# A change to a kernel

A Trainium2 kernel in raw Bass. Each change is traced through the code before it is run; then its result is given, and at the end why.

## The inputs

From the reference program:

~~~python
D_MODEL = 1024
BATCH = 1
SEQ = 256
DEPTH = 2
HG_HEADS = 4
HG_W = D_MODEL // 4
HG_DK = HG_W // HG_HEADS
ML_HEADS = 4
ML_W = D_MODEL // 4
ML_DH = ML_W // ML_HEADS
FX_HEADS = 8
FX_W = D_MODEL // 2
FX_DH = FX_W // FX_HEADS
D_MIX = HG_W + ML_W + FX_W
SPLIT_SIZES = (HG_W, HG_W, HG_W, HG_W, ML_W, ML_W, ML_W, ML_HEADS, ML_HEADS, ML_W, FX_W, FX_W, FX_W, FX_HEADS)
D_IN = 4 * HG_W + 4 * ML_W + 2 * ML_HEADS + 3 * FX_W + FX_HEADS
CONV_K = 4
CHUNK = 64
Q_BLOCK = 128
D_FF = ((8 * D_MODEL // 3 + 127) // 128) * 128
N_EXPERTS = 8
TOP_K = 2
D_FF_EXPERT = 7 * D_MODEL // 2
EXPERT_BLOCK = 256
N_DENSE = (DEPTH + 1) // 2
N_MOE = DEPTH // 2
EPS = 1e-6
kernel_name = "hymba_style_hgrn2_mlstm_fox_moe"
_drawn_inputs = setup_inputs
def setup_inputs(seed: int = 0) -> dict:
    key = jax.random.key(seed)
    ks = jax.random.split(key, 24)
    f32 = jnp.float32
    def nrm(k, shape, scale):
        return jax.random.normal(k, shape, f32) * scale
    return {
        "x": nrm(ks[0], (BATCH, SEQ, D_MODEL), 1.0),
        "attn_norm": 1.0 + nrm(ks[1], (DEPTH, D_MODEL), 0.02),
        "w_in": nrm(ks[2], (DEPTH, D_MODEL, D_IN), D_MODEL ** -0.5),
        "hgrn_lb": nrm(ks[3], (DEPTH, HG_W), 0.5),
        "hgrn_norm": 1.0 + nrm(ks[4], (DEPTH, HG_W), 0.02),
        "mlstm_conv": nrm(ks[5], (DEPTH, CONV_K, 2 * ML_W), CONV_K ** -0.5),
        "mlstm_b_i": nrm(ks[6], (DEPTH, ML_HEADS), 0.1),
        "mlstm_b_f": jnp.linspace(3.0, 6.0, ML_HEADS, dtype=f32)[None, :] + nrm(ks[7], (DEPTH, ML_HEADS), 0.1),
        "mlstm_norm": 1.0 + nrm(ks[8], (DEPTH, ML_W), 0.02),
        "fox_b_f": jnp.linspace(1.0, 6.0, FX_HEADS, dtype=f32)[None, :] + nrm(ks[9], (DEPTH, FX_HEADS), 0.1),
        "w_out": nrm(ks[10], (DEPTH, D_MIX, D_MODEL), D_MIX ** -0.5),
        "ffn_norm": 1.0 + nrm(ks[11], (DEPTH, D_MODEL), 0.02),
        "dense_w_gate": nrm(ks[12], (N_DENSE, D_MODEL, D_FF), D_MODEL ** -0.5),
        "dense_w_up": nrm(ks[13], (N_DENSE, D_MODEL, D_FF), D_MODEL ** -0.5),
        "dense_w_down": nrm(ks[14], (N_DENSE, D_FF, D_MODEL), D_FF ** -0.5),
        "router": nrm(ks[15], (N_MOE, D_MODEL, N_EXPERTS), D_MODEL ** -0.5),
        "moe_w_gate": nrm(ks[16], (N_MOE, N_EXPERTS, D_MODEL, D_FF_EXPERT), D_MODEL ** -0.5),
        "moe_w_up": nrm(ks[17], (N_MOE, N_EXPERTS, D_MODEL, D_FF_EXPERT), D_MODEL ** -0.5),
        "moe_w_down": nrm(ks[18], (N_MOE, N_EXPERTS, D_FF_EXPERT, D_MODEL), D_FF_EXPERT ** -0.5),
        "final_norm": 1.0 + nrm(ks[19], (D_MODEL,), 0.02),
    }
def setup_inputs(seed=0):
    import zlib
    import numpy as np
    out = dict(_drawn_inputs(seed))
    spreads = {}
    factors = {'hgrn_norm': 7.991,
     'mlstm_b_i': 64.0,
     'mlstm_norm': 4.786,
     'final_norm': 22.561,
     'ffn_norm': 2.864}
    for name, (base, spread) in spreads.items():
        noise = np.random.default_rng([zlib.crc32(name.encode()), seed]).standard_normal(out[name].shape)
        drawn = base * np.exp(spread * noise) if base else spread * noise
        out[name] = __import__('jax').numpy.asarray(drawn.astype(out[name].dtype))
    for name, factor in factors.items():
        out[name] = (out[name] * factor).astype(out[name].dtype)
    return out
~~~

## The kernel

This version passes the check below. Parts that the changes do not touch are left out, as marked.

~~~python
from contextlib import ExitStack
import concourse.bass as bass
from concourse import mybir
P = 128
F32 = mybir.dt.float32
F32R = mybir.dt.float32r
I32 = mybir.dt.int32
ALU = mybir.AluOpType
ACT = mybir.ActivationFunctionType
AX = mybir.AxisListType
EPS = 1e-6
BIG = 1e30
BANK = 512
def kernel_body(nc, x, attn_norm, w_in, hgrn_lb, hgrn_norm, mlstm_conv, mlstm_b_i,
# ... lines 15 to 17 left out
    _, SEQ, D = x.shape
    DEPTH = w_in.shape[0]
    T = SEQ // P
    KD = D // P
    HW = hgrn_norm.shape[1]
    FW = D - 2 * HW
# ... lines 24 to 31 left out
    assert (T, KD, HW, FW, DEPTH, NE, CK) == (2, 8, 256, 512, 2, 8, 4)
# ... lines 33 to 39 left out
    FK0, FV0, FF0 = FQ0 + FW, FQ0 + 2 * FW, FQ0 + 3 * FW
    SLABS = [[(HF0, HW), (HQ0, HW)], [(MQ0, 2 * HW)], [(FQ0, FW)], [(FK0, FW)], [(FV0, FW)],
             [(MV0, HW), (MO0, HW)], [(HI0, 2 * HW)]]
# ... lines 43 to 48 stand in the diff
    MIX = 3
    DCH = [(c, min(BANK, DFF - c)) for c in range(0, DFF, BANK)]
    ECH = [(c, BANK) for c in range(0, FE, BANK)]
    MIX_UNITS = len(SLABS) + 2
    DENSE0 = MIX_UNITS
    unit_base = [0, MIX_UNITS + 3 * len(DCH)]
    UNITS = 2 * MIX_UNITS + 3 * len(DCH)
    slot_of = [u % MIX for u in range(MIX_UNITS)] + [u % RING for u in range(3 * len(DCH))] + \
        [u % MIX for u in range(MIX_UNITS)]
    turn_of = [slot_of[:u + 1].count(slot_of[u]) for u in range(UNITS)]
# ... lines 59 to 67 left out
    PIECE = SLOT // 2
# ... lines 69 to 71 left out
    LOADED = 32
# ... lines 73 to 75 left out
    with ExitStack() as ctx:
        def sb(name, shape, dt=F32):
            return ctx.enter_context(nc.sbuf_tensor(name, shape, dt))
        def sem(name):
            return ctx.enter_context(nc.semaphore(name))
        ps = [ctx.enter_context(nc.psum_tensor(f"bank{i}", [P, BANK], F32)) for i in range(8)]
# ... lines 82 to 87 left out
        def phase(which, name, shape, dt=F32):
            at = taken[which]
            n = 1
            for d in shape[1:]:
                n *= d
            taken[which] = at + (n + 7) // 8 * 8
            assert taken[which] <= SHARED, (which, name)
            return nc.alloc_sbuf_tensor_at(name, shape, dt, offset=shared + 4 * at)
        ring = phase("layers", "ring", [P, MIX * SLOT])
        winh = phase("layers", "winh", [P, 2, KD, SEQ], F32R)
        winl = phase("layers", "winl", [P, 2, KD, SEQ], F32R)
        hTh = phase("layers", "hTh", [P, KD, SEQ], F32R)
        hTl = phase("layers", "hTl", [P, KD, SEQ], F32R)
        assert taken["layers"] == RING * SLOT
        last_slot = phase("layers", "attention", [P, 4096])
# ... lines 103 to 111 left out
        HQ = phase("layers", "HQ", [P, 512])
        HK = phase("layers", "HK", [P, 512])
        LF = phase("layers", "LF", [P, 512])
        B = phase("layers", "B", [P, 512])
        DX = phase("layers", "DX", [P, 2, 512])
        QD = phase("layers", "QD", [P, 2, 512])
        KDk = phase("layers", "KDk", [P, 2, 512])
        SC = phase("layers", "SC", [P, 2, 4, P])
        SX = phase("layers", "SX", [P, 2, 2, P])
        HV = phase("layers", "HV", [P, T, HW])
        MC = phase("layers", "MC", [P, 4, SEQ])
        ER = phase("layers", "ER", [P, NH * 384])
        MR = ER[:, 0:4 * (SEQ + 3)].rearrange("p (c t) -> p c t", c=4)
# ... lines 125 to 131 stand in the diff
        MM = sb("MM", [P, 2 * P])
        LM = sb("LM", [P, 8, P])
# ... lines 134 to 137 left out
        GB = sb("GB", [P, DEPTH, 16])
        HNG = sb("HNG", [P, DEPTH, 2 * HW])
        WG = sb("WG", [P, DEPTH, KD, 16])
        RW = sb("RW", [P, KD, NE])
        LB = sb("LB", [P, 5, 2])
        LBT = sb("LBT", [P, 4, 2])
        st = sb("st", [P, 2 * DEPTH + 1, 2, T])
# ... lines 145 to 153 left out
        PCa = PC[:, 0:16].rearrange("p (l c) -> p l c", l=DEPTH)
        PCf = PC[:, 16:32].rearrange("p (l c) -> p l c", l=DEPTH)
        PCc = PC[:, 32:64].rearrange("p (l j c) -> p l j c", l=DEPTH, j=CK)
# ... lines 157 to 199 left out
        w_loaded = [sem(f"slot{i}_loaded") for i in range(RING)]
# ... lines 201 to 228 left out
        s_pp = sem("projection_half")
# ... lines 230 to 252 left out
        s_pv = sem("attn_out")
        s_fo = sem("attn_out_copied")
# ... lines 255 to 266 left out
        s_gr = sem("gate_activations")
        s_g2 = sem("gate_gain_steps")
# ... lines 269 to 275 stand in the diff
        s_ht = sem("dense_hidden")
        s_dd = sem("dense_down")
        s_hTh = sem("hT_high")
        s_hTl = sem("hT_low")
        s_wih = sem("projection_weights_high")
        s_wil = sem("projection_weights_low")
# ... lines 282 to 308 left out
        s_hl = sem("expert_hidden_low")
        s_yh = sem("expert_out_high")
# ... lines 311 to 317 stand in the diff
            return ap.rearrange("p (n m) -> p n m", m=2 ** k)
        def nth_piece(j, q):
# ... lines 320 to 328 stand in the diff
            views = []
            for r in range(3):
                at = slot_of[DENSE0 + 3 * c + r] * SLOT
                w = dring[:, at:at + KD * n]
                if r < 2:
                    views.append(w.rearrange("p (k n) -> p k n", k=KD)[:, :, b * P:(b + 1) * P])
# ... lines 335 to 338 left out
        NPAR = 16 * 5 * DEPTH
# ... lines 340 to 343 left out
        def _(sp):
            sp.dma_start(X[:, :, :], x[0].rearrange("(t p) d -> p t d", p=P)).then_inc(s_x, 16)
            sp.dma_start(PR[0:16, :], attn_norm.rearrange("l (c p) -> (l c) p", p=P)).then_inc(s_rows, 16)
            sp.dma_start(PR[16:32, :], ffn_norm.rearrange("l (c p) -> (l c) p", p=P)).then_inc(s_rows, 16)
            sp.dma_start(PR[32:64, :], mlstm_conv.rearrange("l j (c p) -> (l j c) p", p=P)).then_inc(s_rows, 16)
            sp.dma_start(PR[64:68, :], hgrn_lb.rearrange("l (c p) -> (l c) p", p=P)).then_inc(s_rows, 16)
            for l in range(DEPTH):
                for src, c0, n in ((mlstm_b_i, 0, NH), (mlstm_b_f, NH, NH), (fox_b_f, 2 * NH, NFH)):
                    sp.dma_start(GB[:, l, c0:c0 + n], src[l:l + 1, :].to_broadcast([P, n])).then_inc(s_par, 16)
                wi = w_in[l].rearrange("(k p) n -> p k n", p=P)
                sp.dma_start(WG[:, l, :, 0:2 * NH], wi[:, :, MI0:MI0 + 2 * NH]).then_inc(s_par, 16)
                sp.dma_start(WG[:, l, :, 2 * NH:16], wi[:, :, FF0:FF0 + NFH]).then_inc(s_par, 16)
            def slot(u, k, n):
                r = dring if DENSE0 <= u < unit_base[1] else ring
                return r[:, slot_of[u] * SLOT:slot_of[u] * SLOT + k * n].rearrange("p (k n) -> p k n", k=k)
            released = {}
            def claim(u, s):
                before = [v for v in range(u) if slot_of[v] == s]
# ... lines 362 to 368 stand in the diff
                wr = w.rearrange("(k p) n -> p k n", p=P)
                total = sum(n for _, n in pieces)
                for c0, n in pieces:
                    sp.dma_start(slot(u, KD, total)[:, :, at:at + n], wr[:, :, c0:c0 + n])\
                        .then_inc(w_loaded[s], LOADED // len(pieces))
                    at += n
            def rows(u, w, r0, n):
                s = claim(u, slot_of[u])
                sp.dma_start(slot(u, n // P, D), w[r0:r0 + n, :].rearrange("(j p) n -> p j n", p=P))\
                    .then_inc(w_loaded[s], LOADED)
            for l in range(DEPTH):
# ... lines 380 to 386 stand in the diff
                            sp.dma_start(HNG[:, ll, HW:], mlstm_norm[ll:ll + 1, :].to_broadcast([P, HW])).then_inc(s_hg, 16)
                        sp.dma_start(RW[:, :, :], router[0].rearrange("(k p) e -> p k e", p=P)).then_inc(s_rw, 16)
# ... lines 389 to 395 stand in the diff
                        columns(u, dense_w_gate[0], [(c0, n)])
                        columns(u + 1, dense_w_up[0], [(c0, n)])
                        rows(u + 2, dense_w_down[0], c0, n)
                        blocks = (c0 + n) // P
                        released[u] = released[u + 1] = (s_gul, blocks)
                        released[u + 2] = (s_dwl, blocks)
                        u += 3
            def job(j, e):
                for q, (kind, c, h) in enumerate(ORDER):
                    c0, n = ECH[c]
                    if isinstance(j, int) and q == 4:
                        sp.wait_ge(s_res, 12)
                        sp.dma_start(egain[:, :], ffn_norm[DEPTH - 1:DEPTH, :].to_broadcast([P, D])).then_inc(s_eg0, 16)
                    if q >= RAW or not isinstance(j, int):
                        sp.wait_ge(s_lo, nth_piece(j, q - RAW))
                    else:
# ... lines 412 to 418 stand in the diff
                        k = m // P
                    else:
                        m = D // 2
                        w = moe_w_gate if kind == "gate" else moe_w_up
                        src = w[0, bass.ds(e, 1), h * m:(h + 1) * m, c0:c0 + n]
                        k = m // P
                    sp.dma_start(raw[:, q % RAW, :].rearrange("p (k n) -> p k n", k=k),
                                 src.rearrange("o (k p) n -> p (o k) n", p=P)).then_inc(raw_loaded[q % RAW], 16)
            job(0, 0)
            sp.wait_ge(s_jl, 1)
            njobs = sp.value_load(jobs[0:1, 16:17], min_val=2, max_val=MAXJOBS)
            with sp.Fori(1, njobs) as j:
                e = sp.value_load(jobs[0:1, bass.ds(j, 1)], min_val=0, max_val=NE - 1)
                job(j, e)
            sp.wait_ge(s_lg, 1)
            sp.dma_start(fgain, final_norm.rearrange("(a d) -> a d", a=1).to_broadcast([P, D])).then_inc(s_fg, 16)
            for t in range(T):
                sp.wait_ge(s_fin, t + 1)
                sp.dma_start(out[0, t * P:(t + 1) * P, :], XN[:, t, :]).then_inc(s_out, 16)
            sp.wait_ge(s_out, 16 * T)
        @block.gpsimd
        def _(pool):
# ... lines 441 to 485 left out
            for l in range(DEPTH):
# ... lines 487 to 493 left out
                for k in range(1, LEVELS):
                    pool.wait_ge(s_dx, (LEVELS - 1) * l + k)
                    pool.wait_ge(s_hk, l + 1)
                    if k >= 3:
                        pool.wait_ge(s_lp, LEVELS * l + k - 1)
                    elif l:
                        pool.wait_ge(s_lp, LEVELS * l)
# ... lines 501 to 504 left out
                pool.wait_ge(s_hg, 16 * 2 * DEPTH)
# ... lines 506 to 514 left out
            for t in range(T):
                pool.wait_ge(s_xt, 4 * (2 * DEPTH - 1) + 2 * t + 2)
# ... lines 517 to 520 left out
        def _(act):
            def square_sums(i, njobs=None):
                if i == 0:
                    act.wait_ge(s_x, 16)
                elif i < 2 * DEPTH:
                    act.wait_ge(s_res, 4 * i)
                for t in range(T):
                    if i == 2 * DEPTH:
                        act.wait_ge(s_ca, 4 * njobs + 2 * t + 2)
                    act.activation(XN[:, t, :], X[:, t, :], ACT.Square, accum_out=st[:, i, 0, t:t + 1]).then_inc(s_ss, 1)
            def evacuate(l, i):
                act.wait_ge(s_pp, NHALF * l + i + 1)
# ... lines 533 to 535 left out
                if i == 0:
                    act.copy(FZ, b[:, :]).then_inc(s_pe, 1)
                elif i == 1:
                    act.copy(HQ[:, :], b[:, :]).then_inc(s_pe, 1)
                elif i in (2, 3):
                    act.wait_ge(s_pad, l + 1)
                    act.copy(MR[:, 2 * t:2 * t + 2, CK - 1:], two).then_inc(s_pe, 1)
                elif i in (4, 5):
                    act.mul(FQ[:, 2 * t:2 * t + 2, :], two, SCALE).then_inc(s_pe, 1)
                elif i in (6, 7):
                    act.copy(FK[:, 2 * t:2 * t + 2, :], two).then_inc(s_pe, 1)
                elif i in (8, 9):
                    act.copy(FV[:, :, 256 * t:256 * t + 256], two).then_inc(s_pe, 1)
                else:
# ... lines 550 to 561 stand in the diff
                    act.wait_ge(s_hT, n + b + 1)
                    act.copy(dst[:, c:c + 4, t * P:(t + 1) * P], hT[:, c:c + 4, t * P:(t + 1) * P]).then_inc(s_hTh, 1)
            def log1p_exp_neg_abs(dst, src, s, v, bias=None):
                if bias is None:
                    act.activation(dst, src, ACT.Abs).then_inc(s, 1)
                else:
                    for c in range(2):
                        ins = act.activation(dst[:, 256 * c:256 * c + 256], src[:, 256 * c:256 * c + 256], ACT.Abs,
# ... lines 570 to 586 left out
            def attn_turned(l, g):
                for p in range(2):
                    act.wait_ge(s_tp, 6 * l + 2 * g + p + 1)
                    if g:
                        act.wait_ge(s_pv, 3 * l + g)
                    act.copy(PT[:, p * 512:p * 512 + 512], ps[6][:, :]).then_inc(s_te, 1)
# ... lines 593 to 601 stand in the diff
                if l == 0:
                    act.wait_ge(s_lb, 1)
                    log1p_exp_neg_abs(LB[:, 1, :], LB[:, 0, :], s_lba, 0)
                if l:
                    weights_high(l, 0)
                turned_high(l, hTh, 8 * l)
                if not l:
                    weights_high(l, 0)
                weights_high(l, 1)
# ... lines 611 to 613 left out
                act.wait_ge(s_pe, NHALF * l + 1)
# ... lines 615 to 626 left out
                for k in range(STEPS):
                    if 1 <= k < LEVELS:
                        act.wait_ge(s_d0, (LEVELS - 1) * l + k)
                        act.activation(DX[:, k % 2, :], DX[:, k % 2, :], ACT.Abs).then_inc(s_dxa, 1)
                        act.wait_ge(s_dxa, (LEVELS - 1) * l + k)
# ... lines 632 to 643 left out
                    if k >= 8 and k - 8 < 3:
                        attn_turned(l, k - 8)
# ... lines 646 to 651 stand in the diff
                act.wait_ge(s_ho, l + 1)
                act.copy(OM[:, :, 0:NH, :], ps[0][:, :].rearrange("p (t h d) -> p t h d", t=T, h=NH)).then_inc(s_oc, 1)
# ... lines 654 to 656 left out
                                   ACT.Abs).then_inc(s_dn, 1)
                act.wait_ge(s_oc, l + 1)
# ... lines 659 to 666 stand in the diff
                        for r, w in enumerate(block_weights(i)[0:2]):
                            u = DENSE0 + 3 * (i // 4) + r
                            act.wait_ge(w_loaded[slot_of[u]], LOADED * turn_of[u])
                            if i >= 2:
                                act.wait_ge(s_gu, i - 1)
                            act.copy(guh[:, i % 2, r, :, :], w).then_inc(s_guh, 1)
# ... lines 673 to 675 left out
                    for i in range(NB):
# ... lines 677 to 681 left out
                        act.wait_ge(w_loaded[slot_of[u]], LOADED * turn_of[u])
                        if i >= 2:
                            act.wait_ge(s_dd, i - 1)
                        act.copy(dwh[:, i % 2, :], block_weights(i)[2]).then_inc(s_dwh, 1)
                        act.wait_ge(s_ht, i + 1)
                        act.copy(HTh[:, i % 2, :], HT[i % 4]).then_inc(s_hdh, 1)
                        if i + 2 < NB:
                            gate_up_high(i + 2)
            def tokens_high(j):
                for b in range(2):
                    act.wait_ge(s_gx, 2 * j + b + 1)
                    act.copy(xeh[:, 4 * b:4 * b + 4, :], ps[2 + b][:, :].rearrange("p (c s) -> p c s", c=4)).then_inc(s_xh, 1)
# ... lines 694 to 698 left out
            def piece_high(j, q):
                act.wait_ge(raw_loaded[q % RAW], 16 * (NPC // RAW) * j + 16 * (q // RAW + 1))
                act.wait_ge(s_used, nth_use(j, q - SPLIT))
                act.copy(high[:, q % SPLIT, :], raw[:, q % RAW, :]).then_inc(s_hi, 1)
# ... lines 703 to 709 left out
            def job(j, is_last=False):
                out_high(j)
                for q in range(SPLIT, NPC):
                    piece_high(j, q)
                    p = q - (SPLIT - 1)
                    if q == 9:
                        act.wait_ge(s_sT, j + 1)
                        act.copy(gslot[:, :], ps[7][:, SEQ:SEQ + 1])
                        act.copy(selT[:, :], ps[7][:, 0:SEQ]).then_inc(s_sTc, 1)
                    if ORDER[p][0] == "gate" and ORDER[p][2] == 1:
# ... lines 720 to 724 left out
                        if c:
                            act.wait_ge(s_et, NCH * j + c)
                            act.copy(hdh[:, (c - 1) % 2, :], ps[6][:, :]).then_inc(s_hh, 1)
                act.wait_ge(s_et, NCH * j + NCH)
                act.copy(hdh[:, (NCH - 1) % 2, :], ps[6][:, :]).then_inc(s_hh, 1)
# ... lines 730 to 738 left out
            square_sums(2 * DEPTH, last + 1)
        @block.vector
        def _(dve):
# ... lines 742 to 753 left out
            def turned_low(high_, low_, n):
                for b in range(4):
                    t, c = b // 2, 4 * (b % 2)
                    v = (slice(None), slice(c, c + 4), slice(t * P, (t + 1) * P))
                    dve.wait_ge(s_hTh, n + b + 1)
                    dve.tensor_tensor(low_[v], hT[v], high_[v].bitcast(F32), ALU.subtract).then_inc(s_hTl, 1)
            def gate_up_low(i):
                for r, w in enumerate(block_weights(i)[0:2]):
                    dve.wait_ge(s_guh, 2 * i + r + 1)
# ... lines 763 to 770 stand in the diff
                    for t in range(T):
                        ready(n, t)
                        xs = X[:, t, n * BANK:(n + 1) * BANK]
                        dve.tensor_tensor(xs, xs, ps[4 + 2 * n + t][:, :], ALU.add).then_inc(s_res, 1)
            def level_difference(l, k):
                if k >= 3:
                    dve.wait_ge(s_kd, (LEVELS - 1) * l + k - 2)
                elif l:
                    dve.wait_ge(s_kd, (LEVELS - 1) * l)
                d = DX[:, k % 2, :]
                if k < 8:
                    v, h = halves(B[:, :], k), 2 ** (k - 1)
                    dve.tensor_tensor(halves(d, k), v, bc(v[:, :, h - 1:h], [P, 512 // (2 * h), 2 * h]), ALU.subtract)\
                        .then_inc(s_d0, 1)
                else:
                    v = B[:, :].rearrange("p (c t s) -> p c t s", c=2, t=T)
                    w = d.rearrange("p (c t s) -> p c t s", c=2, t=T)
                    dve.tensor_tensor(w[:, :, 0, :], v[:, :, 0, :], bc(v[:, :, 0, P - 1:P], [P, 2, P]), ALU.subtract)
                    dve.tensor_copy(w[:, :, 1, :], v[:, :, 1, :]).then_inc(s_d0, 1)
            def level_queries(l, k):
                dve.wait_ge(s_dx, (LEVELS - 1) * l + k)
                if k >= 3:
                    dve.wait_ge(s_lp, LEVELS * l + k - 1)
                dve.tensor_tensor(QD[:, k % 2, :], HQ[:, :], DX[:, k % 2, :], ALU.mult).then_inc(s_qd, 1)
            def level_copy(l, k):
                dve.wait_ge(s_lp, LEVELS * l + k + 1)
                if k == 0:
                    dve.wait_ge(s_pad, l + 1)
                for p in range(2):
                    if k < 8:
                        ins = dve.copy_predicated(SC[:, p, :, :], bc(LM[:, k, :].bitcast(I32).unsqueeze(1), [P, 4, P]),
                                                  ps[2 + p][:, :].rearrange("p (b t) -> p b t", b=4))
                    else:
                        ins = dve.tensor_copy(SX[:, p, :, :], ps[2 + p][:, 0:256].rearrange("p (c t) -> p c t", c=2))
                ins.then_inc(s_lc, 1)
# ... lines 806 to 821 left out
            def convolve(l, j):
                dve.wait_ge(s_pe, NHALF * l + 4)
# ... lines 824 to 834 left out
            def lower_bound():
                dve.wait_ge(s_lba, 3)
                dve.wait_ge(s_lb, 1)
                dve.scalar_tensor_tensor(out=LB[:, 2, :], in0=LB[:, 0, :], scalar=0.0, in1=LB[:, 1, :],
                                         op0=ALU.min, op1=ALU.subtract).then_inc(s_lb, 1)
# ... lines 840 to 844 left out
                dve.tensor_tensor(LB[:, 4, :], LB[:, 3, :], LB[:, 2, :], ALU.subtract).then_inc(s_lb, 1)
# ... lines 846 to 848 left out
            dve.tensor_tensor(LB[:, 0, :], PCl[:, 1, :], PCl[:, 0, :], ALU.subtract).then_inc(s_lb, 1)
            for l in range(DEPTH):
# ... lines 851 to 866 left out
                dve.scalar_tensor_tensor(out=GA[:, 1, :, :], in0=GA[:, 0, :, :], scalar=0.0, in1=GA[:, 3, :, :],
                                         op0=ALU.min, op1=ALU.subtract).then_inc(s_ls, 1)
# ... lines 869 to 872 left out
                dve.wait_ge(s_pe, NHALF * l + 1)
                h2 = 2 * l
                dve.scalar_tensor_tensor(out=LS, in0=FZ, scalar=0.0, in1=TMP, op0=ALU.min, op1=ALU.subtract).then_inc(s_h2, 1)
# ... lines 876 to 878 left out
                dve.tensor_tensor(aa[:, :, :], GA[:, 0, :, 0:NH], cb, ALU.subtract).then_inc(s_a, 1)
                dve.tensor_copy(bb[:, :, :], cb).then_inc(s_a, 1)
                lf = LS
                if l:
# ... lines 883 to 887 left out
                    weights_low(l, 3)
# ... lines 889 to 896 left out
                for c in range(4):
                    v = slice(c * P, (c + 1) * P)
                    dve.tensor_tensor_scan(B[:, v], lf[:, v], MM[:, P:2 * P], 0.0, ALU.add, ALU.add).then_inc(s_b, 1)
                dve.wait_ge(s_b, 4 * l + 4)
                if not l:
                    weights_low(l, 3)
                level_difference(l, 1)
                for k in range(STEPS):
                    if 1 <= k < LEVELS:
# ... lines 906 to 912 stand in the diff
                            if t:
                                dve.wait_ge(s_g, T * l + t)
# ... lines 915 to 921 left out
                    if k == 6:
                        dve.wait_ge(s_gb, l + 1)
                        dve.wait_ge(s_cv, 4 * CK * (l + 1))
                        for h in range(NH):
                            g = ps[4 + h // 2][:, (h % 2) * SEQ:(h % 2 + 1) * SEQ]
                            dve.scalar_tensor_tensor(out=E[:, h // 2, h % 2, 0:SEQ], in0=g, scalar=aa[:, 0, h:h + 1],
                                                     in1=MM[:, :], op0=ALU.add, op1=ALU.min).then_inc(s_e0, 1)
                            dve.scalar_tensor_tensor(out=E[:, h // 2, h % 2, SEQ:], in0=g[:, P:], scalar=aa[:, 1, h:h + 1],
# ... lines 930 to 943 stand in the diff
                    n = v.stop - v.start
                    for q in range(2):
# ... lines 946 to 959 left out
                for t in range(T):
                    dve.wait_ge(s_hr, T * l + t + 1)
                    dve.wait_ge(s_oh, T * (l + 1))
                    dve.tensor_tensor(OM[:, t, :, :], OM[:, t, :, :], bc(hs[:, 1, t, :].unsqueeze(2), [P, 2 * NH, DH]),
                                      ALU.mult).then_inc(s_on, 1)
# ... lines 965 to 972 stand in the diff
                    gate_up_low(0)
                turned(2 * l + 1, PCf[:, l, :])
                if l == 0:
                    turned_low(dTh, dTl, 4)
                    gate_up_low(1)
                    for i in range(NB):
                        dve.wait_ge(s_dwh, i + 1)
                        dve.tensor_tensor(dwl[:, i % 2, :], block_weights(i)[2], dwh[:, i % 2, :].bitcast(F32),
                                          ALU.subtract).then_inc(s_dwl, 1)
# ... lines 982 to 984 left out
                        dve.tensor_tensor(HTl[:, i % 2, :], HT[i % 4], HTh[:, i % 2, :].bitcast(F32), ALU.subtract)\
# ... lines 986 to 989 left out
            def piece_low(j, q):
                dve.wait_ge(s_hi, nth_piece(j, q))
                dve.tensor_tensor(low[:, q % SPLIT, :], raw[:, q % RAW, :], high[:, q % SPLIT, :].bitcast(F32),
                                  ALU.subtract).then_inc(s_lo, 1)
# ... lines 994 to 1061 left out
            def tokens_low(j):
                for b in range(2):
                    dve.wait_ge(s_xh, 2 * j + b + 1)
                    dve.tensor_tensor(xel[:, 4 * b:4 * b + 4, :], ps[2 + b][:, :].rearrange("p (c s) -> p c s", c=4),
                                      xeh[:, 4 * b:4 * b + 4, :].bitcast(F32), ALU.subtract).then_inc(s_xl, 1)
            def out_low(j):
                for n in range(2):
                    dve.wait_ge(s_yh, 2 * j + n + 1)
                    v = slice(n * BANK, (n + 1) * BANK)
                    dve.scalar_tensor_tensor(out=yel[:, v], in0=ps[4 + n][:, :], scalar=gslot[:, 0:1],
                                             in1=yeh[:, v].bitcast(F32), op0=ALU.mult, op1=ALU.subtract).then_inc(s_yl, 1)
# ... lines 1073 to 1078 left out
            def hidden_low(j, c):
                dve.wait_ge(s_hh, NCH * j + c + 1)
                dve.tensor_tensor(hdl[:, c % 2, :], ps[6][:, :], hdh[:, c % 2, :].bitcast(F32), ALU.subtract).then_inc(s_hl, 1)
# ... lines 1082 to 1125 left out
            dve.wait_ge(s_rms, 2 * DEPTH + 1)
            dve.wait_ge(s_fg, 16)
            for t in range(T):
                dve.scalar_tensor_tensor(out=XN[:, t, :], in0=X[:, t, :], scalar=st[:, 2 * DEPTH, 1, t:t + 1], in1=fgain,
                                         op0=ALU.mult, op1=ALU.mult).then_inc(s_fin, 1)
        @block.tensor
        def _(pe):
            def three(o, xh, xl, wh, wl, first, last):
                pe.matmul(o, xh, wh, start=first, stop=False)
                pe.matmul(o, xh, wl, start=False, stop=False)
                return pe.matmul(o, xl, wh, start=False, stop=last)
            def turn(i):
                for b in range(4):
                    t, c0 = b // 2, 4 * (b % 2)
                    pe.wait_ge(s_xn, 2 * i + t + 1)
# ... lines 1141 to 1153 stand in the diff
                for f in range(2):
                    o, v = b[:, f * SEQ:(f + 1) * SEQ], slice(f * P, (f + 1) * P)
                    for k in range(KD):
                        if FEATURE_MAJOR[s]:
                            ins = three(o, wh[:, k, v], wl[:, k, v], hTh[:, k, :], hTl[:, k, :], k == 0, k == KD - 1)
                        else:
                            ins = three(o, hTh[:, k, v], hTl[:, k, v], wh[:, k, :], wl[:, k, :], k == 0, k == KD - 1)
                ins.then_inc(s_pp, 1)
            def level(l, k):
# ... lines 1163 to 1167 left out
                else:
                    pe.wait_ge(s_qd, (LEVELS - 1) * l + k)
                    pe.wait_ge(s_kd, (LEVELS - 1) * l + k)
                    pe.wait_ge(s_lc, LEVELS * l + k)
                    q, kk = QD[:, k % 2, :], KDk[:, k % 2, :]
                for c in range(2):
                    for p in range(2):
                        r = slice(DH * p, DH * p + DH)
                        if k < 8:
                            for t in range(T):
                                v = slice(c * SEQ + t * P, c * SEQ + (t + 1) * P)
# ... lines 1179 to 1184 left out
            def attn_scores(l, g):
                if g == 0:
                    pe.wait_ge(s_e0, 8 * (l + 1))
                    pe.wait_ge(s_pe, NHALF * l + 8)
# ... lines 1189 to 1214 left out
            def attn_apply(l, g):
                pe.wait_ge(s_te, 6 * l + 2 * g + 2)
                pe.wait_ge(s_pe, NHALF * l + 10)
                pe.wait_ge(s_em, l + 1)
                if g:
                    pe.wait_ge(s_fo, 3 * l + g)
# ... lines 1221 to 1233 left out
            for l in range(DEPTH):
# ... lines 1235 to 1249 left out
                for k in range(STEPS):
# ... lines 1251 to 1273 left out
                    if k == 10:
                        pe.wait_ge(s_mc, l + 1)
                        pe.wait_ge(s_lc, LEVELS * (l + 1))
                        for h in range(NH):
                            c, p = h // 2, h % 2
                            r = slice(DH * p, DH * p + DH)
# ... lines 1280 to 1283 left out
                for h in range(NH):
                    c, p = h // 2, h % 2
                    r = slice(DH * p, DH * p + DH)
                    ins = pe.matmul(ps[4 + p][:, c * P:(c + 1) * P], MC[r, 2 + c, P:SEQ], MC[r, c, P:SEQ], start=True, stop=True)
                ins.then_inc(s_qk, 1)
                pe.wait_ge(s_pe, NHALF * (l + 1))
                for h in range(NH):
                    c, p = h // 2, h % 2
                    v = slice(h * DH, (h + 1) * DH)
# ... lines 1293 to 1298 left out
                for t in range(T):
                    for h in range(NH):
                        e = E[:, h // 2, h % 2, :]
                        o = ps[1 + t][:, h * (DH + 1):(h + 1) * (DH + 1)]
                        ins = pe.matmul(o, e[:, t * P:(t + 1) * P], VM[:, 0, h, :], start=True, stop=(t == 0))
# ... lines 1304 to 1316 stand in the diff
                    om = OM[:, t, :, :].rearrange("p h d -> p (h d)")
                    for c in range(4):
# ... lines 1319 to 1330 stand in the diff
                turn(2 * l + 1)
                if l == 0:
                    pe.wait_ge(s_hTl, 8)
                    def down(i):
                        pe.wait_ge(s_dwl, i + 1)
                        pe.wait_ge(s_hdl, i + 1)
                        for n in range(2):
                            w = slice(n * BANK, (n + 1) * BANK)
                            for t in range(T):
                                v = slice(t * P, (t + 1) * P)
                                ins = three(ps[4 + 2 * n + t][:, :], HTh[:, i % 2, v], HTl[:, i % 2, v],
                                            dwh[:, i % 2, w], dwl[:, i % 2, w], i == 0, i == NB - 1)
                        ins.then_inc(s_dd, 1)
                    for i in range(NB):
# ... lines 1345 to 1347 left out
                        for r in range(2):
                            for k in range(KD):
                                ins = three(ps[i % 4][:, r * SEQ:(r + 1) * SEQ], guh[:, i % 2, r, k, :], gul[:, i % 2, r, k, :],
                                            dTh[:, k, :], dTl[:, k, :], k == 0, k == KD - 1)
# ... lines 1352 to 1357 left out
            for t in range(T):
                pe.wait_ge(s_hT, 4 * (2 * DEPTH - 1) + 2 * t + 2)
# ... lines 1360 to 1379 left out
            def combine(j, i, last=False):
# ... lines 1381 to 1389 left out
                pe.matmul(b[:, :], st_, yel[:, n * BANK:(n + 1) * BANK], start=False, stop=True).then_inc(s_cz, 1)
# ... lines 1391 to 1465 left out
~~~

## The check

Each version is built for the chip and then run in the instruction-level simulator with its race detector on. The run must end, and the outputs must be finite and agree with the reference within bounds. A version can fail by a data race, a semaphore race, a deadlock, NaN or inf, wrong values, a read of memory that it has not written, or a refusal by the build. The simulator fills memory that was never written with NaN and refuses most reads of bytes that still belong to an earlier tile.

## Change 1, to the kernel above

~~~diff
--- before.py
+++ after.py
@@ -43,6 +43,7 @@
     FEATURE_MAJOR = [True, True, True, True, False, False, False]
     NHALF = 2 * len(SLABS)
     STEPS = NHALF - 2
+    WPIECES = NHALF + 4
     LEVELS = 9
     SLOT = KD * BANK
     RING = 6
@@ -125,7 +126,8 @@
         E = ER[:, :].rearrange("p (c q n) -> p c q n", c=2, q=2)
         VM = phase("layers", "VM", [P, T, NH, DH + 1])
         G2 = phase("layers", "G2", [P, T, 2 * NH, DH])
-        mixT = phase("layers", "mixT", [P, KD, SEQ])
+        foxT = phase("layers", "foxT", [P, 4, SEQ])
+        mixh, mixl = hTh, hTl
         ident = sb("ident", [P, P])
         UO = sb("UO", [P, 2 * P])
         NM = sb("NM", [P, P])
@@ -269,7 +271,11 @@
         s_on = sem("heads_normalised")
         s_og = sem("heads_gated")
         s_mt = sem("mix_turned")
-        s_me = sem("mix_turned_copied")
+        s_mh = sem("mix_high")
+        s_ml = sem("mix_low")
+        s_fh = sem("fox_high")
+        s_fl = sem("fox_low")
+        s_wf = sem("fox_out_projection")
         s_wo = sem("out_projection")
         s_gu = sem("dense_gate_up")
         s_sg = sem("dense_silu")
@@ -311,7 +317,6 @@
         s_yl = sem("expert_out_low")
         s_cz = sem("expert_combined")
         s_ca = sem("expert_added")
-        s_me1 = sem("mix_turned_copied_tile1")
         s_gi = sem("mlstm_g_turned")
         s_fin = sem("final_scaled")
         def halves(ap, k):
@@ -320,9 +325,14 @@
             return NPC * j + q + 1
         def nth_use(j, q):
             return NPC * j + q + 1 + SPLIT
-        def half_columns(u, h):
-            w = ring[:, slot_of[u] * SLOT:(slot_of[u] + 1) * SLOT].rearrange("p (k n) -> p k n", k=KD)
-            return w[:, :, h * SEQ:(h + 1) * SEQ]
+        def mixer_weights(l, i):
+            q = i - NHALF
+            u = unit_base[l] + (i // 2 if q < 0 else len(SLABS) + q % 2)
+            w = ring[:, slot_of[u] * SLOT:(slot_of[u] + 1) * SLOT]
+            if q < 0:
+                return u, w.rearrange("p (k n) -> p k n", k=KD)[:, :, i % 2 * SEQ:(i % 2 + 1) * SEQ]
+            r = 1 - q // 2
+            return u, w[:, r * PIECE:(r + 1) * PIECE].rearrange("p (k n) -> p k n", k=KD)
         def block_weights(i):
             c, b = i // 4, i % 4
             n = DCH[c][1]
@@ -362,7 +372,7 @@
                 if before:
                     sp.wait_ge(*released[before[-1]])
                 if s >= MIX and u < unit_base[1] and not before:
-                    sp.wait_ge(s_pp, NHALF)
+                    sp.wait_ge(s_wo, 4)
                 return s
             def columns(u, w, pieces):
                 s, at = claim(u, slot_of[u]), 0
@@ -380,7 +390,7 @@
                 u = unit_base[l]
                 for i, pieces in enumerate(SLABS):
                     columns(u + i, w_in[l], pieces)
-                    released[u + i] = (s_wil, NHALF * l + 2 * i + 2)
+                    released[u + i] = (s_wil, WPIECES * l + 2 * i + 2)
                     if l == 0 and i == 0:
                         for ll in range(DEPTH):
                             sp.dma_start(HNG[:, ll, 0:HW], hgrn_norm[ll:ll + 1, :].to_broadcast([P, HW])).then_inc(s_hg, 16)
@@ -389,7 +399,7 @@
                 u += len(SLABS)
                 for n in range(2):
                     columns(u + n, w_out[l], [(n * BANK, BANK)])
-                    released[u + n] = (s_wo, 4 * l + 2 * n + 2)
+                    released[u + n] = (s_wil, WPIECES * l + NHALF + 2 + n + 1)
                 u += 2
                 if l == 0:
                     for c0, n in DCH:
@@ -412,7 +422,7 @@
                         if q < 2 * MIX:
                             claim(UNITS, q // 2)
                         else:
-                            sp.wait_ge(s_pp, NHALF * DEPTH)
+                            sp.wait_ge(s_wo, 4 * DEPTH)
                     if kind == "down":
                         m = n // 2
                         src = moe_w_down[0, bass.ds(e, 1), c0 + h * m:c0 + (h + 1) * m, :]
@@ -550,12 +560,11 @@
                     dst = (VM[:, :, :, 0:DH], G2[:, :, NH:, :],
                            HV[:, :, :].rearrange("p t (h d) -> p t h d", h=NH), G2[:, :, 0:NH, :])[i - 10]
                     act.copy(dst, b[:, :].rearrange("p (t h d) -> p t h d", t=T, h=NH)).then_inc(s_pe, 1)
-                if i + 2 < NHALF:
-                    weights_high(l, i + 2)
+                weights_high(l, i + 2)
             def weights_high(l, i):
-                u = unit_base[l] + i // 2
+                u, src = mixer_weights(l, i)
                 act.wait_ge(w_loaded[slot_of[u]], LOADED * turn_of[u])
-                act.copy(winh[:, i % 2, :, :], half_columns(u, i % 2)).then_inc(s_wih, 1)
+                act.copy(winh[:, i % 2, :, :], src).then_inc(s_wih, 1)
             def turned_high(l, dst, n):
                 for b in range(4):
                     t, c = b // 2, 4 * (b % 2)
@@ -593,9 +602,9 @@
             def attn_out(l, g):
                 act.wait_ge(s_pv, 3 * l + g + 1)
                 if g == 0:
-                    act.copy(mixT[:, 4:8, 0:P], ps[7][:, :].rearrange("p (c t) -> p c t", c=4)).then_inc(s_fo, 1)
+                    act.copy(foxT[:, :, 0:P], ps[7][:, :].rearrange("p (c t) -> p c t", c=4)).then_inc(s_fo, 1)
                 else:
-                    act.copy(mixT[:, 2 + 2 * g:4 + 2 * g, P:SEQ],
+                    act.copy(foxT[:, 2 * g - 2:2 * g, P:SEQ],
                              ps[7][:, 0:256].rearrange("p (c t) -> p c t", c=2)).then_inc(s_fo, 1)
             for l in range(DEPTH):
                 square_sums(2 * l)
@@ -646,6 +655,7 @@
                     if k == 8:
                         act.wait_ge(s_cv, 4 * CK * (l + 1))
                         act.activation(MC[:, :, :], MC[:, :, :], ACT.Silu).then_inc(s_mc, 1)
+                act.copy(mixh[:, 4:8, :], foxT[:, :, :]).then_inc(s_fh, 1)
                 act.wait_ge(s_pe, NHALF * (l + 1))
                 act.activation(G2[:, :, 0:NH, :], G2[:, :, 0:NH, :], ACT.Silu)
                 act.activation(G2[:, :, NH:, :], G2[:, :, NH:, :], ACT.Tanh, scale=0.5).then_inc(s_gr, 1)
@@ -659,8 +669,13 @@
                 for t in range(T):
                     act.wait_ge(s_oh, T * l + t + 1)
                     act.activation(SQ[:, t, :, :], OM[:, t, :, :], ACT.Square).then_inc(s_sq, 1)
-                act.wait_ge(s_mt, T * l + 1)
-                act.copy(mixT[:, 0:4, 0:P], ps[3][:, :].rearrange("p (c t) -> p c t", c=4)).then_inc(s_me, 1)
+                for n in range(2):
+                    act.wait_ge(s_wf, 2 * l + n + 1)
+                    weights_high(l, NHALF + 2 + n)
+                for t in range(T):
+                    act.wait_ge(s_mt, T * l + t + 1)
+                    b = ps[3] if t == 0 else ps[0]
+                    act.copy(mixh[:, 0:4, t * P:(t + 1) * P], b[:, :].rearrange("p (c t) -> p c t", c=4)).then_inc(s_mh, 1)
                 square_sums(2 * l + 1)
                 if l == 0:
                     def gate_up_high(i):
@@ -763,8 +778,8 @@
                     ins = dve.tensor_tensor(gul[:, i % 2, r, :, :], w, guh[:, i % 2, r, :, :].bitcast(F32), ALU.subtract)
                 ins.then_inc(s_gul, 1)
             def weights_low(l, i):
-                dve.wait_ge(s_wih, NHALF * l + i + 1)
-                dve.tensor_tensor(winl[:, i % 2, :, :], half_columns(unit_base[l] + i // 2, i % 2),
+                dve.wait_ge(s_wih, WPIECES * l + i + 1)
+                dve.tensor_tensor(winl[:, i % 2, :, :], mixer_weights(l, i)[1],
                                   winh[:, i % 2, :, :].bitcast(F32), ALU.subtract).then_inc(s_wil, 1)
             def add_residual(ready):
                 for n in range(2):
@@ -906,7 +921,7 @@
                         level_queries(l, k)
                         if k + 1 < LEVELS:
                             level_difference(l, k + 1)
-                    if k == 0:
+                    if k == 1:
                         dve.wait_ge(s_aT, l + 1)
                         for t in range(T):
                             v = slice(t * P, (t + 1) * P)
@@ -930,14 +945,17 @@
                                                      in1=MM[:, 0:P], op0=ALU.add, op1=ALU.min).then_inc(s_e0, 1)
                     if 8 <= k < 11:
                         attn_max(l, k - 8)
-                    if 1 <= k <= LEVELS:
+                    if k == 0:
+                        level_copy(l, 0)
+                    if 2 <= k <= LEVELS:
                         level_copy(l, k - 1)
                     if 2 <= k < 2 + CK:
                         convolve(l, k - 2)
                     if 8 <= k < 11:
                         attn_weights(l, k - 8)
-                    if k + 4 < NHALF:
-                        weights_low(l, k + 4)
+                    weights_low(l, k + 4)
+                dve.wait_ge(s_fh, l + 1)
+                dve.tensor_tensor(mixl[:, 4:8, :], foxT[:, :, :], mixh[:, 4:8, :].bitcast(F32), ALU.subtract).then_inc(s_fl, 1)
                 dve.wait_ge(s_e, l + 1)
                 for r, b0, v in ((0, 2, slice(0, SEQ)), (1, 4, slice(SEQ, SEQ + P))):
                     dve.wait_ge(s_qk, 2 * l + r + 1)
@@ -965,8 +983,14 @@
                     dve.wait_ge(s_on, T * l + t + 1)
                     dve.wait_ge(s_g2, 2 * l + 2)
                     dve.tensor_tensor(OM[:, t, :, :], OM[:, t, :, :], G2[:, t, :, :], ALU.mult).then_inc(s_og, 1)
-                dve.wait_ge(s_mt, T * l + 2)
-                dve.tensor_copy(mixT[:, 0:4, P:SEQ], ps[0][:, :].rearrange("p (c t) -> p c t", c=4)).then_inc(s_me1, 1)
+                weights_low(l, NHALF + 2)
+                weights_low(l, NHALF + 3)
+                for t in range(T):
+                    dve.wait_ge(s_mh, T * l + t + 1)
+                    v = (slice(None), slice(0, 4), slice(t * P, (t + 1) * P))
+                    b = ps[3] if t == 0 else ps[0]
+                    dve.tensor_tensor(mixl[v], b[:, :].rearrange("p (c t) -> p c t", c=4), mixh[v].bitcast(F32),
+                                      ALU.subtract).then_inc(s_ml, 1)
                 add_residual(lambda n, t: dve.wait_ge(s_wo, 4 * l + 2 * n + t + 1))
                 normalise(2 * l + 1)
                 if l == 0:
@@ -1141,13 +1165,10 @@
                     for c in range(4):
                         ins = pe.transpose(ps[b][:, c * P:(c + 1) * P], XN[:, t, (c0 + c) * P:(c0 + c + 1) * P], ident[:, :])
                     ins.then_inc(s_xt, 1)
-            def unit(u, k, n):
-                pe.wait_ge(w_loaded[slot_of[u]], LOADED * turn_of[u])
-                return ring[:, slot_of[u] * SLOT:slot_of[u] * SLOT + k * n].rearrange("p (k n) -> p k n", k=k)
             def project(l, i):
                 s = i // 2
                 pe.wait_ge(s_hTl, 8 * l + 4)
-                pe.wait_ge(s_wil, NHALF * l + i + 1)
+                pe.wait_ge(s_wil, WPIECES * l + i + 1)
                 if i >= 2:
                     pe.wait_ge(s_pe, NHALF * l + i - 1)
                 b, wh, wl = ps[i % 2], winh[:, i % 2, :, :], winl[:, i % 2, :, :]
@@ -1304,13 +1325,22 @@
                         if t:
                             ins = pe.matmul(o, e[:, SEQ:SEQ + P], VM[:, 1, h, :], start=False, stop=True)
                     ins.then_inc(s_num, 1)
+                def out_project(n, t, r):
+                    v = slice(t * P, (t + 1) * P)
+                    wh = winh[:, n, :, :].rearrange("p k n -> p (k n)")
+                    wl = winl[:, n, :, :].rearrange("p k n -> p (k n)")
+                    for k in range(4):
+                        w = slice(k * BANK, (k + 1) * BANK)
+                        ins = three(ps[4 + 2 * n + t][:, :], mixh[:, 4 * r + k, v], mixl[:, 4 * r + k, v], wh[:, w], wl[:, w],
+                                    r == 1 and k == 0, r == 0 and k == 3)
+                    return ins
                 pe.wait_ge(s_fo, 3 * (l + 1))
-                wo = [unit(unit_base[l] + len(SLABS) + n, KD, BANK) for n in range(2)]
+                pe.wait_ge(s_fl, l + 1)
                 for n in range(2):
+                    pe.wait_ge(s_wil, WPIECES * l + NHALF + n + 1)
                     for t in range(T):
-                        for k in range(4, 8):
-                            pe.matmul(ps[4 + 2 * n + t][:, :], mixT[:, k, t * P:(t + 1) * P], wo[n][:, k, :],
-                                      start=(k == 4), stop=False)
+                        ins = out_project(n, t, 1)
+                    ins.then_inc(s_wf, 1)
                 for t in range(T):
                     pe.wait_ge(s_og, T * l + t + 1)
                     b = ps[3] if t == 0 else ps[0]
@@ -1319,12 +1349,10 @@
                         ins = pe.transpose(b[:, c * P:(c + 1) * P], om[:, c * P:(c + 1) * P], ident[:, :])
                     ins.then_inc(s_mt, 1)
                 for n in range(2):
+                    pe.wait_ge(s_wil, WPIECES * l + NHALF + 2 + n + 1)
                     for t in range(T):
-                        pe.wait_ge(s_me if t == 0 else s_me1, l + 1)
-                        for k in range(4):
-                            ins = pe.matmul(ps[4 + 2 * n + t][:, :], mixT[:, k, t * P:(t + 1) * P], wo[n][:, k, :],
-                                            start=False, stop=(k == 3))
-                        ins.then_inc(s_wo, 1)
+                        pe.wait_ge(s_ml, T * l + t + 1)
+                        out_project(n, t, 0).then_inc(s_wo, 1)
                 if l == DEPTH - 1:
                     pe.wait_ge(s_res, 12)
                     pe.matmul(ps[0][:, 0:2], ident[:, :], UO[:, 0:2], start=True, stop=True).then_inc(s_used, SPLIT)
~~~

### Trace

**Step 1. Inventory of the hunks.**
- Constants: `WPIECES` = 14 + 4 = 18 weight pieces a layer.
- Buffers: `mixT` [P,8,256] becomes `foxT` [P,4,256]; `mixh, mixl` alias `hTh, hTl`.
- Semaphores: `s_me` and `s_me1` go; `s_mh`, `s_ml`, `s_fh`, `s_fl`, `s_wf` arrive.
- `half_columns` becomes `mixer_weights(l, i)`, covering pieces 0..17.
- SP: `claim` waits `s_wo` 4; `released` uses `s_wil` with stride 18, also for w_out; the expert job waits `s_wo` 8.
- ACT: `weights_high(l, i + 2)` unconditional; `attn_out` writes `foxT`; a new copy to `mixh[:, 4:8]`; pieces 16, 17; `mixh[:, 0:4]` from banks 3 and 0.
- DVE: stride 18; the `s_aT` block moves to k=1 and `level_copy(l, 0)` to k=0; low parts of fox and mix; pieces 14..17.
- PE: `unit` removed; `out_project` issues split matmuls into banks 4..7.

**Step 2. Piece map.** For i=14, q=0: u is the first w_out unit, r=1, columns 2048..4095 of the slot, which are k=4..7. i=15 is the second unit, r=1. i=16 and 17 give r=0 for the two units. `winh[:, i % 2]` holds 8×256 = 2048 elements, flattened by `"p k n -> p (k n)"` and cut at `k * BANK`, so piece k is w_out row block 4r+k. It multiplies `mixh[:, 4 * r + k, v]`. Shapes and rows match.

**Step 3. Counts.** ACT issues pieces 0 and 1, then evacuations 0..13 issue 2..15, then 16 and 17: 18 a layer. DVE reaches i=15 in its loop at k=11 through `weights_low(l, k + 4)`, then issues 16 and 17. Layer 1 therefore starts at 18. The first w_out unit uses pieces 14 and 16, so its release is 18l+17; the second is 18l+18. `WPIECES * l + NHALF + 2 + n + 1` gives exactly these.

**Step 4. Are the split weights overwritten too early?** Piece 14 goes to `winh[0]` in evacuation 12, behind `s_pp` 14l+13, so projection 12 has finished. Piece 15 follows `s_pp` 14l+14. Piece 16 waits `s_wf` 2l+1 and piece 17 waits 2l+2, after the fox matmuls that read halves 0 and 1. The `winl` writes wait on `s_wih`, which follows those waits. Closed.

**Step 5. Dense ring over the alias.** ring, winh, winl, hTh and hTl total 12288+4096+4096+2048+2048 = 24576 = 6×4096 elements. Slots 3..5 cover winh to hTl. Their first claim now waits `s_wo` 4, the last of the four layer 0 output increments. The expert load waits 8 for the same region. `high`'s first use is also behind the `s_res` 12 gate. Closed.

**Step 6. Does `mixh` overwrite a live hTh?** The last hTh reader is projection 13, and evacuation 13 waits for `s_pp` 14(l+1). The loop body is partly left out, but pieces up to 15 must be issued there for PE's first fox matmul. DVE writes `mixl[:, 4:8]` after `s_fh`, which ACT issues later. Layer 1's `turned_high` comes after the residuals that need `s_wo`. This alias holds.

**Step 7. PSUM.** Each (n, t) has its own bank 4+2n+t. `start` is true only at r=1, k=0, and the stop at r=0, k=3. The transposes between the two halves go to banks 3 and 0, so no clear hits an open group. ACT reads bank 3 or 0 after `s_mt`, and DVE reads it after `s_mh`, so the two readers do not meet.

**Step 8. The moved level copy.** Could k=0 on DVE stall? `level_copy(l, 0)` waits `s_lp` 9l+1 and `s_pad` l+1. ACT's evacuation 2 already needs `s_pad` before piece 4, which DVE consumes at k=0. Whether PE reaches level 0 before anything fed by the moved `s_aT` block stands in left-out lines; nothing printed shows a cycle.

**Step 9. Cycle at the tail.** PE's fox half needs `s_fo`, `s_fl` and pieces 14, 15. DVE gives `s_fl` before `dve.wait_ge(s_e, l + 1)`. ACT's wait on `s_wf` comes after its squares, which feed DVE's normalisation; PE reaches `s_wf` without `s_og`. No cycle is seen.

**Step 10. Who makes `foxT` visible to the new ACT copy?** The reader is `act.copy(mixh[:, 4:8, :], foxT[:, :, :]).then_inc(s_fh, 1)`, placed right after the loop. The writers are the three `attn_out` copies on the same engine, each `.then_inc(s_fo, 1)`. No `s_fo` wait is printed on ACT.

For g=0 and g=1, PE's `attn_apply` waits `s_fo` 3l+g, so `s_pv` 3l+3, on which ACT waits for g=2, implies both have completed. The g=2 copy writes `foxT[:, 2:4, P:SEQ]`. `attn_turned(l, 2)` runs at k=10 and must precede it, so it is issued at about k=11. The only printed `s_fo` wait for 3(l+1) is PE's, which does not hold ACT.

**Step 11. Could another wait imply it?** A later evacuation 13 would wait on `s_pp` and `w_loaded`; projections wait on `s_wil` and `s_pe`, none derived from the third `s_fo`. The `act.wait_ge(s_pe, NHALF * (l + 1))` stands after the new copy and counts other copies.

**Step 12. Does queue order suffice?** The Trainium skill, on VectorE, says consecutive operations do not make a same-engine read-after-write safe, and reports the same staleness for a ScalarE accumulator output fed to the next instruction. The kernel follows this on ACT: it waits on its own `s_dxa` before reusing `DX`, on its own `s_oc` before OM, and on its own `s_pe` before the in-place Silu. The mixT version had PE as reader, behind `s_fo`; the new ACT reader lacks that wait.

**Step 13. Remaining reads.** DVE's `mixl` subtraction waits `s_fh`, and the `s_mh`/`s_ml` pair is ordered by its waits. The split operands are F32R tiles, and space shrinks.

**Step 14. Weighing.** Indexing, counts, ring releases and accumulation close. The unordered write and read of `foxT[:, 2:4, 128:256]` on ACT stands on every schedule, unless a left-out line waits for it. It would be met first in layer 0. The forecast is a data race; the unprinted PE order around the moved level copy is a lesser risk.

Verdict before the run: it fails with a data race (chance of passing: 21 in 100).

### Result

The version failed with a data race.

~~~text
RaceCondition: Single-core race (core 0)
READ(foxT_69) without proper synchronization with prior op WRITE(foxT_69) which is Activation instruction #90, but this READ is only synchronized with Activation instructions through #87.
Prior Instruction I-958 : ACT TensorCopy wait:S[attn_out]>=3 out=[dt.float32@foxT_69_set+640:[[1024, 128], [256, 2], [1, 128]]] in=[dt.float32@bank7_set:[[512, 128], [1, 256]]]  update:S[attn_out_copied]++1
Current Instruction I-959 : ACT TensorCopy out=[dt.float32r@hTh_52_set+1024:[[2048, 128], [1, 1024]]] in=[dt.float32@foxT_69_set:[[1024, 128], [1, 1024]]]  update:S[fox_high]++1
~~~

## Trying a fix

Step 10 found this fault. I-958 is the g=2 `attn_out` copy, behind `attn_out` >= 3, writing `foxT[:, 2:4, P:SEQ]` at offset 640; I-959 is the `s_fh` copy reading all of `foxT`. ACT is known complete only through #87, the write is #90. ACT needs `s_fo` at 3(l+1).

~~~diff
--- before.py
+++ after.py
@@ -656,4 +656,5 @@
                         act.wait_ge(s_cv, 4 * CK * (l + 1))
                         act.activation(MC[:, :, :], MC[:, :, :], ACT.Silu).then_inc(s_mc, 1)
+                act.wait_ge(s_fo, 3 * (l + 1))
                 act.copy(mixh[:, 4:8, :], foxT[:, :, :]).then_inc(s_fh, 1)
                 act.wait_ge(s_pe, NHALF * (l + 1))
~~~

Each layer raises `s_fo` three times, all on ACT before this line, so 3(l+1) is reached only when the g=2 write has completed, and the wait cannot block on later work. DVE's read of `foxT` follows through `s_fh`. No buffer or count changes. The remaining risk is a second fault hidden by the first, in the reuse of `hTh` and `hTl`, the dense ring's claim or the moved level copy, where some lines are left out. Chance of passing: 77 in 100.

The patched version passed the check.

The run confirms that the added wait closes the reported pair and that no second fault was hidden on the simulated schedule; the patched version was not run on a chip. It cures the fault with the order needed and undoes no part of the change. The calls of `attn_out` stand in left-out lines; that the g=2 copy comes before the new copy is shown by the message, which names I-958 as prior to I-959.

## Why change 1 failed

The rule that decides the case comes from the message: a read on the engine that wrote the bytes still needs that write's completion. Before the change, PE read these bytes from `mixT`, behind `pe.wait_ge(s_fo, 3 * (l + 1))`; that wait remains but does not hold ACT.

The staleness that the Trainium skill reports on ScalarE is of an accumulator output used by the next instruction. Here a plain copy follows a copy, and it reaches the bytes in question only in its second half, so whether a chip would read stale values here is unclear.

The trace in hindsight. Steps 10 to 12 decided it, and they hold: of the three `attn_out` copies, the g=2 copy alone was uncovered.

Recounted: 18 pieces a layer, releases at 18l+17 and 18l+18, and 12288+4096+4096+2048+2048 = 24576 all hold.

Steps 6, 8, 10 and 11 leaned partly on left-out lines; for steps 10 and 11 the message settles that none of those lines ordered this write and read. The moved `level_copy(l, 0)` of step 8, and the alias and the tail of steps 6 and 9, are unchanged in the patched version, which passed in the simulator.

To carry over. When a change adds a reader of a buffer on the engine that also writes it, check that a wait or an explicit drain ahead of this reader on its own engine implies, directly or through other engines, that each write it reads has completed. A wait on the former reader's engine covers it only if the new reader waits for something that comes after that wait.
